# A change to a kernel

A Trainium2 kernel in raw Bass. Each change is traced through the code before it is run; then its result is given, and at the end why.

## The inputs

From the reference program:

~~~python
D_MODEL = 1024
BATCH = 1
SEQ = 1024
DEPTH = 1
DEC_BATCH = 8
DEC_SEQ = 8
PAST_LEN = 4096
PAGE_SIZE = 128
HG_HEADS = 4
HG_DIM = 128
HG_WIDTH = HG_HEADS * HG_DIM
HG_CHUNK = 64
LB_FLOOR = 1e-30
S5_GROUP = 16
S5_GROUPS = 32
S5_WIDTH = S5_GROUP * S5_GROUPS
S5_STATE = 64
NSA_HEADS = 8
NSA_KV = 2
NSA_REP = NSA_HEADS // NSA_KV
HEAD_DIM = 64
NSA_WIDTH = NSA_HEADS * HEAD_DIM
CMP_LEN = 32
CMP_STRIDE = 16
CMP_HIDDEN = 128
SEL_BLOCK = 64
SEL_TOPN = 16
SEL_QBLK = 64
WINDOW = 512
WIN_QBLK = 128
N_BUCKETS = 32
MAX_DIST = 128
N_BRANCH = 3
BR_WIDTH = 512
D_FF = -(-8 * D_MODEL // (3 * 256)) * 256
KV_W = NSA_KV * HEAD_DIM
IN_SPLITS = (HG_WIDTH, HG_WIDTH, HG_WIDTH, HG_WIDTH, S5_WIDTH, NSA_WIDTH, KV_W, KV_W, KV_W, KV_W, KV_W, KV_W, 3 * NSA_HEADS, D_MODEL, D_MODEL, D_MODEL)
N_IN = sum(IN_SPLITS)
IN_OFFSETS = tuple(sum(IN_SPLITS[:i + 1]) for i in range(len(IN_SPLITS) - 1))
NEG = -1e30
FORCE = 1e9
F32 = jnp.float32
~~~

The reference program's inputs, by name, type and shape:

~~~text
x_prompt: float32 [1, 1024, 1024]
x_sample: float32 [8, 8, 1024]
cache_nsa_kv: float32 [1, 320, 128, 4, 2, 64]
cache_win_kv: float32 [1, 8, 512, 2, 2, 64]
state_hgrn: float32 [1, 8, 4, 128, 128]
state_s5_re: float32 [1, 8, 32, 64]
state_s5_im: float32 [1, 8, 32, 64]
page_table: int32 [8, 32]
norm_mix: float32 [1, 1024]
w_in: float32 [1, 1024, 6936]
hg_lb_logits: float32 [1, 512]
hg_out_norm: float32 [1, 128]
s5_a_re: float32 [1, 32, 64]
s5_a_im: float32 [1, 32, 64]
s5_log_dt: float32 [1, 32]
s5_b_re: float32 [1, 32, 64, 16]
s5_b_im: float32 [1, 32, 64, 16]
s5_c_re: float32 [1, 32, 16, 64]
s5_c_im: float32 [1, 32, 16, 64]
s5_d: float32 [1, 512]
s5_w_glu: float32 [1, 512, 512]
nsa_qk_norm: float32 [1, 4, 64]
cmp_pe: float32 [1, 2, 32, 64]
cmp_w1: float32 [1, 2, 2048, 128]
cmp_w2: float32 [1, 2, 128, 64]
rel_bias: float32 [32, 8]
w_branch: float32 [1, 3, 512, 1024]
w_out: float32 [1, 1024, 1024]
norm_ffn: float32 [1, 1024]
w_gate_up: float32 [1, 1024, 5632]
w_down: float32 [1, 2816, 1024]
~~~

## The kernel

This version passes the check below. Parts that the changes do not touch are left out, as marked.

~~~python
import concourse.bass as bass
from concourse import mybir
from contextlib import ExitStack, contextmanager
import numpy as np
F32 = mybir.dt.float32
I32 = mybir.dt.int32
ACT = mybir.ActivationFunctionType
ALU = mybir.AluOpType
AX = mybir.AxisListType
P = 128
BANK = 512
D = 1024
KD = D // P
TP = 1024
SB, ST = 8, 8
T = TP + SB * ST
PAST = 4096
# ... lines 18 to 20 left out
HD = 64
NH, NG, NR = 8, 2, 4
# ... lines 23 to 25 left out
NTOK = 2328
TOK_CHUNK = NTOK // 6
C_SU, C_HI, C_NQ, C_KV, C_NGATE = 0, 512, 1024, 1536, 2304
R_HQ, R_HF, R_HG, R_GATES = 0, 512, 1024, 1536
NQKV = 512 + 768
STRIP = 2048
STRIP_AT = 1023
SKEW = STRIP + NH * ST
N_BUCKETS, MAX_DIST, WINDOW = 32, 128, 512
CMP_HID, CMP_STRIDE, CMP_LEN = 128, 16, 32
# ... lines 36 to 44 left out
R32 = mybir.dt.float32r
# ... lines 46 to 49 left out
    pe.matmul(out, w_lo, x_hi, start=first, stop=False)
    pe.matmul(out, w_hi, x_lo, start=False, stop=False)
    return pe.matmul(out, w_hi, x_hi, start=False, stop=last)
class GateWeights:
    def __init__(self, nc, ctx, new_sem):
        self.last_feat = new_sem("last_feat")
        self.token_hi = ctx.enter_context(nc.sbuf_tensor("wt_hi", [P, 2, KD, TOK_CHUNK], R32))
        at = nc.sbuf_base - 4 * 2 * KD * TOK_CHUNK
        shape, n = [P, 2, KD, P], 4 * 2 * KD * P
        assert 2 * n <= 4 * 2 * KD * TOK_CHUNK
        self.w = nc.alloc_sbuf_tensor_at("gw", shape, F32, offset=at)
        self.lo = nc.alloc_sbuf_tensor_at("gw_lo", shape, R32, offset=at)
        self.hi = nc.alloc_sbuf_tensor_at("gw_hi", shape, R32, offset=at + n)
# ... lines 63 to 73 left out
def project_stage(nc, gates, w_gates, x_t, g_mix, x, x_lo, x_hi, w_feat, w_tok, feat_out, tok_out, a_re, a_im, log_dt, b_in, c_in, d_in, h0_in, ident_in, s5_rows, h_prompt, h_sample):
# ... lines 75 to 80 left out
    with ExitStack() as ctx:
        new_sem = ctx.enter_context(stage_semaphores(nc))
        sb = lambda name, shape: ctx.enter_context(nc.sbuf_tensor("np_" + name, shape, F32))
        sb_r = lambda name, shape: ctx.enter_context(nc.sbuf_tensor("np_" + name, shape, R32))
        sem = lambda name, ahead=0: new_sem("np_" + name, ahead)
        rstd = sb("rstd", [P, T])
        sq = sb("sq", [P, 2, T])
# ... lines 88 to 109 left out
        ident = sb("ident", [P, P])
        h_end_p = sb("h_end_p", [P, 2, NPR, 1])
        h_end_s = sb("h_end_s", [P, 2, NPR, SB])
        ps = ctx.enter_context(nc.psum_tensor("np_ps", [P, 8, BANK], F32))
# ... lines 114 to 124 left out
        x_in, gain_in, ones_set, squared, sq_used = [sem(f"x_in{k}") for k in range(KD)], sem("gain_in"), sem("ones_set"), sem("squared"), sem("sq_used")
# ... lines 126 to 135 left out
        S = {n: sem("s_" + n) for n in
             ("par_in tab_in rows_in grouped u_tr u_copied step_set exp_in exp_done sin_in sin_done w_set wt_tr wt_copied ca_set k_mm k_copied toep_zero toep_in "
              "x_mm x_copied h_set y_mm y_sum gelu y_tr y_copied stored h_stored").split()}
        NF = w_feat.shape[0]
        NT = w_tok.shape[0]
# ... lines 141 to 152 left out
        def _(sp):
# ... lines 154 to 162 left out
            def load_rows(q):
                stored = NTL * (1 if (q + 1) * QW <= TOK_CHUNK else 2)
                for r in range(RING):
                    sp.wait_ge(t_out[r], 16 * len(range(r, stored, RING)))
                if q >= 1:
                    sp.wait_ge(S["grouped"], 2 * q)
                cols = slice(q * QW, (q + 1) * QW)
                sp.dma_start(rows_in, tok_out[0:TP, cols].rearrange("(c s) n -> c s n", s=SC)).then_inc(S["rows_in"], 16)
                sp.dma_start(small_rows, tok_out[TP:T, cols].rearrange("(c s) n -> c s n", s=SC)).then_inc(S["rows_in"], 16)
# ... lines 172 to 698 left out
ENG = mybir.EngineType
def page_ids(nc, table, at, n, engine, n_pages):
    _, ids = nc.values_load_multi_w_load_instructions(table[0:1, at:at + n], engines=(engine,), min_val=0, max_val=n_pages - 1,
                                                      skip_runtime_bounds_check_because="every transfer checks its own address")
    return ids
class CompressWeights:
    TOP = 229344 - 4 * (2 * 16 * CMP_HID + 2 * 16)
    def __init__(self, nc, new_sem):
        def at(name, shape, offset, dt=F32):
            return nc.alloc_sbuf_tensor_at("cw_" + name, shape, dt, offset=offset)
        n = 4 * 2 * 16 * CMP_HID
        self.w1 = at("w1", [P, 2, 16, CMP_HID], self.TOP)
        self.w1_lo = at("w1_lo", [P, 2, 16, CMP_HID], self.TOP, R32)
        self.pe_cols = at("pe_cols", [P, 2, 16], self.TOP + n)
        self.loaded = new_sem("cw_loaded")
# ... lines 714 to 719 stand in the diff
        R2, NB = 2 * NH * ST, PAST // CMP_STRIDE - 1
        self.table = sb("table", [1, SB * PAST // P], I32)
        self.ident = sb("ident", [P, P])
        self.rep = sb("rep", [R2, R2])
        self.pick = sb("pick", [R2, NH])
        self.gates_in = sb("gates_in", [R2, SB // 2, 3 * NH])
        self.q_diag = sb("q_diag", [P, SB, NH * ST])
        self.new_k = sb("new_k", [P, 2, SB * ST])
        self.near = sb("near", [R2, 264])
        self.win_bias = sb("win_bias", [R2, WINDOW + ST])
        self.cmp_bias = sb("cmp_bias", [R2, NB])
# ... lines 731 to 737 stand in the diff
    NCHK = PAST // CMP_STRIDE
    NPG = PAST // P
    PU = TP // 256
    PCHK = TP // CMP_STRIDE
    RAW = NCHK + 2
    NB = NCHK - 1
# ... lines 744 to 752 left out
    units = [NU if b < SB else PU for b, s in steps]
    groups = [n // 2 for n in units]
    before = [sum(groups[:k]) for k in range(NST + 1)]
# ... lines 756 to 770 left out
    with ExitStack() as ctx:
# ... lines 772 to 808 stand in the diff
        rows_in, rows_stored = [sem(f"rows_in{n}") for n in range(3)], [sem(f"rows_stored{n}") for n in range(3)]
# ... lines 810 to 812 left out
        ctx.enter_context(nc.allow_non_contiguous_dma(reason="small strided tables, once"))
# ... lines 814 to 820 stand in the diff
            sp.wait_ge(table_in, 16)
            def load_rows(t):
                t0, tn = TILES[t]
                if t >= 3:
                    sp.wait_ge(rows_stored[t % 3], 32 * (t // 3))
                    sp.wait_ge(tr, nth[("rows", t - 3, 1)] + 1)
                sp.dma_start(rows[0:tn, t % 3].rearrange("p h d -> p (h d)"), tok[t0:t0 + tn, C_NQ:C_NQ + NQKV]).then_inc(rows_in[t % 3], 16)
            def load_gates(x):
                for h in range(2):
                    sp.dma_start(st.gates_in[h * R + x * ST:h * R + (x + 1) * ST], tok[TP:T, C_NGATE:C_NGATE + 24].rearrange("(b h q) x -> h q b x", h=2, q=ST)[h]).then_inc(tables_in, 16)
            def load_tables(h):
                sp.wait_ge(skewed_set, 32)
                at = slice(h * R, (h + 1) * R)
                def skewed_rows(w, lo, *dims):
                    return bass.AP(tensor=skewed.tensor, offset=skewed[w, R - ST + lo:R - ST + lo + 1].offset, ap=[[SKEW - 1, R], *dims])
                sp.dma_start(st.near[at], skewed_rows(0, STRIP_AT - 256, [1, 264])).then_inc(tables_in, 16)
                sp.dma_start(st.win_bias[at], skewed_rows(1, STRIP_AT - WINDOW, [1, WINDOW + ST])).then_inc(tables_in, 16)
                lo = STRIP_AT - (PAST - (CMP_LEN - 1)) + CMP_STRIDE * CMP_FAR
                sp.dma_start(st.cmp_bias[at, CMP_FAR:].unsqueeze(2), skewed_rows(0, lo, [CMP_STRIDE, NB - CMP_FAR], [1, 1])).then_inc(tables_in, 16)
            def load_queries():
                sp.wait_ge(turned_stored, 16 * NTL)
                sp.wait_ge(pad_set, 2)
                for h in range(NH):
                    g = h // NR
# ... lines 845 to 858 stand in the diff
                        load_rows(2 * b - 1)
                    if u == 14 and 2 <= b and 2 * b < NTL:
                        load_rows(2 * b)
                    if u == 8 and b == 1:
                        for dst, src in ((st.rep[:], rep_in), (st.pick[:], pick_in)):
# ... lines 864 to 870 left out
            for u in range(PU):
                sp.wait_ge(paired_set, NU * SB + u - SLOTS + 1)
                sp.dma_start(pages[:, u], tok[u * 256:(u + 1) * 256, C_KV:C_KV + 256].rearrange("(p t) c -> p t c", t=2)).then_inc(unit_in[u], 16)
# ... lines 874 to 889 left out
        def _(pool):
            pool.memset(eps[:], EPS)
            pool.memset(raw_hi[:, :, :, :, NCHK:RAW].bitcast(F32), 0.0)
            pool.memset(raw_lo[:, :, :, :, NCHK:RAW].bitcast(F32), 0.0).then_inc(pad_set, 1)
            def store_rows(t):
# ... lines 895 to 898 left out
                pool.dma_start(qkv[t0:t0 + tn, :], r).then_inc(rows_stored[t % 3], 16)
# ... lines 900 to 910 stand in the diff
                        store_rows(2 * b - 2)
                if b == 0:
# ... lines 913 to 919 stand in the diff
            for g in range(NG):
                act.dma_start(k_norm[g * HD:(g + 1) * HD], qk_norm[1:2, :].rearrange("o d -> d o")).then_inc(const_in, 16)
            act.dma_start(buckets[:], rel_ext).then_inc(hot_in[0], 16)
            for n in range(2):
                act.dma_start(hot[:, n], HOT[:, n * BANK:(n + 1) * BANK]).then_inc(hot_in[n], 16)
            def gelu(k):
# ... lines 926 to 932 stand in the diff
                    act.wait_ge(out_mm, k - 1)
                act.activation(hid[:, k % 2, :, 0:n], ps[:, 4 + k % 2, 0:2 * n].rearrange("p (g i) -> p g i", g=2), ACT.Gelu_apprx_tanh, bias=hid_bias[:, k % 2:k % 2 + 1]).then_inc(gelu_done, 1)
            def keys_of(k):
                b = steps[k][0]
                return kt_all[:, b] if b < SB else kp[:]
            def square(k):
# ... lines 939 to 941 left out
                act.activation(sq[:, 0:16 * units[k]], keys_of(k), ACT.Square).then_inc(squared, 1)
            def take_root(k):
                n = 16 * units[k]
# ... lines 945 to 947 left out
                act.activation(rt[:, 0:n], ps[:, 6, NCHK:NCHK + n], ACT.Sqrt, bias=eps[:, 0:1]).then_inc(root, 1)
# ... lines 949 to 960 left out
            def skew_strips(w):
                for n in range(2):
                    act.wait_ge(strip_stored[n], 16 * (NSTRIP // 4) * (w + 1))
                rows_of = bass.AP(tensor=skewed.tensor, offset=skewed[w, R - ST:R - ST + 1].offset, ap=[[ST * (SKEW - 1), NH], [SKEW, ST], [1, STRIP]])
                act.dma_start(rows_of, strips[w].unsqueeze(1).to_broadcast([NH, ST, STRIP])).then_inc(skewed_set, 16)
# ... lines 966 to 974 stand in the diff
                if 3 <= i < NST + 3 and steps[i - 3][1] == 0:
                    square(i - 3)
                for m in range(groups[i] if i < NST else 0):
# ... lines 978 to 982 left out
                    for g in range(2):
                        last = act.activation(raw_hi[:, i % 2, g, :, 32 * m:32 * m + 32].rearrange("p j (u c) -> p u j c", u=2),
                                              ps[:, at % 4, :].rearrange("p (u g c j) -> p u g j c", u=2, g=2, c=16)[:, :, g], ACT.Copy)
# ... lines 986 to 1002 left out
            act.wait_ge(copied, 16 * (NH + 1))
# ... lines 1004 to 1010 stand in the diff
                    pe.wait_ge(taken, n - 3)
                return n % 4
            def turn(k, m):
                b, s = steps[k]
                pe.wait_ge(paired_set, NU * b + 2 * m + 2)
                x = bank_for(("unit", k, m))
                for u in range(2):
                    for g in range(2):
                        last = pe.transpose(ps[:, x, (2 * u + g) * P:(2 * u + g + 1) * P],
                                            paired[:, 2 * m + u, 2 * s + g].rearrange("p t d -> p (t d)"), ident[:])
# ... lines 1021 to 1033 left out
            def out(k):
                b, s = steps[k]
                n = 16 * units[k]
                if k == 0:
                    pe.wait_ge(const_in, N_CONST)
                pe.wait_ge(gelu_done, k + 1)
                if k >= 2:
                    pe.wait_ge(out_copied, k - 1)
                if s == 0:
                    for g in range(2):
                        last = pe.matmul(ps[g * HD:(g + 1) * HD, 6, 0:n], w2[:, 0], hid[:, 0, g, 0:n], start=True, stop=True)
                else:
                    for c in range((n + P - 1) // P):
                        w = min(P, n - c * P)
                        for g in range(2):
                            last = pe.matmul(ps[0:w, 7, (2 * c + g) * HD:(2 * c + g + 1) * HD], hid[:, 1, g, c * P:c * P + w], w2[:, 1], start=True, stop=True)
                last.then_inc(out_mm, 1)
            def variance(k):
# ... lines 1052 to 1062 stand in the diff
            for k in range(NST + 3):
                if k >= NST:
# ... lines 1065 to 1070 left out
                n = 16 * units[k]
                if k < 2:
                    pe.wait_ge(w1_split, k + 1)
                pe.wait_ge(taken, nth[("unit", k, groups[k] - 1)] + 1)
                if k >= 2:
                    pe.wait_ge(gelu_done, k - 1)
# ... lines 1077 to 1093 left out
        def _(dve):
            def copy_out(k):
# ... lines 1096 to 1098 left out
                if s == 0:
                    if k >= 2:
                        dve.wait_ge(root, k // 2)
                    dve.tensor_copy(kt_all[:, b] if b < SB else kp[:], ps[:, 6, 0:n]).then_inc(out_copied, 1)
                elif b < SB:
                    dve.tensor_copy(v_all[:, b].rearrange("p c d -> p (c d)"), ps[:, 7, 0:2 * P]).then_inc(out_copied, 1)
# ... lines 1105 to 1136 left out
            def take_rows(t):
# ... lines 1138 to 1140 left out
                for x, (h0, hn) in enumerate(((0, 4), (4, 2))):
                    at = nth[("rows", t, x)]
                    dve.wait_ge(tr, at + 1)
                    dve.tensor_copy(turned[:, h0:h0 + hn, 0:tn], ps[:, at % 4, 0:hn * P].rearrange("p (h t) -> p h t", t=P)[:, :, 0:tn]).then_inc(taken, 1)
            def take_strip(n):
                at = nth[("strip", n)]
                dve.wait_ge(tr, at + 1)
# ... lines 1148 to 1157 stand in the diff
                    at = nth[("unit", i, m)]
                    dve.wait_ge(hi_set, before[i] + m + 1)
# ... lines 1160 to 1171 left out
                    if m == min(5, n_groups - 1):
                        if i >= 2:
                            copy_out(i - 2)
# ... lines 1175 to 1180 stand in the diff
                    if i < NST + 2:
                        copy_out(i - 2)
                    if i - 4 < NST and steps[i - 4][1] == 0:
                        normalise(i - 4)
def sample_attention_stage(nc, cache, win_cache, qkv, overlap_in, st, out_t):
    NB = PAST // CMP_STRIDE - 1
    NPG = PAST // P
    NS = PAST // 64 + 1
# ... lines 1189 to 1196 left out
    with ExitStack() as ctx:
        new_sem = ctx.enter_context(stage_semaphores(nc))
        sb = lambda name, shape, dt=F32: ctx.enter_context(nc.sbuf_tensor("sa_" + name, shape, dt))
        sem = lambda name, ahead=0: new_sem("sa_" + name, ahead)
# ... lines 1201 to 1212 left out
        gates = sb("gates", [R2, NP2, 3])
# ... lines 1214 to 1220 left out
        rep, pick, ident, table = st.rep, st.pick, st.ident, st.table
        gates_in, q_diag, new_k, near, win_bias, cmp_bias, kt_all, v_all = st.gates_in, st.q_diag, st.new_k, st.near, st.win_bias, st.cmp_bias, st.cmp_kt, st.cmp_v
        overlap = sb("overlap", [P, 2, NS])
        ps = ctx.enter_context(nc.psum_tensor("sa_ps", [P, 8, BANK], F32))
# ... lines 1225 to 1228 left out
        turned, copied = sem("turned"), sem("copied")
        sc_mm, sc_taken = sem("sc_mm"), sem("sc_taken")
        cs_neg, cs_exp, cs_norm, cpt_tr, cpt_copied = (sem(n) for n in "cs_neg cs_exp cs_norm cpt_tr cpt_copied".split())
        blk_mm, blk_copied, oc_taken, rep_mm, rep_copied = (sem(n) for n in "blk_mm blk_copied oc_taken rep_mm rep_copied".split())
        ws_neg, ws_exp, ow_mm, ow_taken = (sem(n) for n in "ws_neg ws_exp ow_mm ow_taken".split())
        sel_neg, sel_exp, os_part, out_set, ot_tr, ot_copied, stored = (sem(n) for n in "sel_neg sel_exp os_part out_set ot_tr ot_copied stored".split())
        block = ctx.enter_context(nc.Block())
        ctx.enter_context(nc.allow_non_contiguous_dma(reason="small strided tables, once"))
        NT = NPG // 4 + 1
# ... lines 1238 to 1250 left out
        def _(sp):
            for p in range(NP2):
# ... lines 1253 to 1256 left out
                for n in range(NCK):
                    for h in range(2):
# ... lines 1259 to 1262 left out
                        ids = page_ids(nc, table, (2 * p + h) * NPG + 4 * n, 3, ENG.SP, cache.shape[0])
# ... lines 1264 to 1266 left out
        def _(pool):
            for p in range(NP2):
                for n in range(NCK):
                    if p >= 2:
                        pool.wait_ge(os_part, (p - 2) * NT + n + 1)
                    for h in range(2):
                        ids = page_ids(nc, table, (2 * p + h) * NPG + 4 * n, 4, ENG.Pool, cache.shape[0])
# ... lines 1274 to 1598 left out
class GluInputs:
    NK = 4
    TOP = 229344 - 4 * (2 * KD * T + P)
    def __init__(self, nc, new_sem):
        self.act_in = nc.alloc_sbuf_tensor_at("tr_act_in", [P, 2, KD, T], F32, offset=self.TOP)
        self.act_in_r = nc.alloc_sbuf_tensor_at("tr_act_in_r", [P, 2, KD, T], R32, offset=self.TOP)
        self.ident = nc.alloc_sbuf_tensor_at("tr_ident", [P, P], F32, offset=self.TOP + 4 * 2 * KD * T)
        flat = self.act_in[:].rearrange("p s k t -> p (s k t)")
        part = lambda k, n: flat[:, k * T:k * T + n]
        self.y = self.act_in[:, 0, self.NK:2 * self.NK]
        self.rows = part(KD, len(TILES) * 512).rearrange("p (n c) -> p n c", c=512)
        self.w = part(KD + 6, self.NK * 512).rearrange("p (k n) -> p k n", n=512)
        self.loaded = new_sem("glu_loaded")
        self.last_rows = new_sem("last_rows")
# ... lines 1613 to 1616 left out
def prompt_attention_stage(nc, ahead, ahead_in, heads_t, qkv, tok, copies, copies_w, kt_cmp, v_cmp, ident_in, out_rows):
    NT = TP // P
# ... lines 1619 to 1621 left out
    with ExitStack() as ctx:
        new_sem = ctx.enter_context(stage_semaphores(nc))
        sb = lambda name, shape: ctx.enter_context(nc.sbuf_tensor("pa_" + name, shape, F32))
# ... lines 1625 to 1629 left out
        v_all = sb("v_all", [P, 3, NT, P])
        vc = sb("vc", [NB, P])
        ident = sb("ident", [P, P])
# ... lines 1633 to 1638 left out
        gates = sb("gates", [P, NT, 3, NH])
# ... lines 1640 to 1642 left out
        ps = ctx.enter_context(nc.psum_tensor("pa_ps", [P, 8, BANK], F32))
        S = {n: new_sem("pa_" + n) for n in
             ("keys_in values_in gates_in gate_exp sel_mm win_mm sel_neg win_neg exp_done pt_tr pt_copied o_mm o_read tile_set passed anyc k_zero k_hi k_split q_hi q_split").split()}
# ... lines 1646 to 1651 left out
        def at(n):
            return n // NT, ORDER[n % NT]
# ... lines 1654 to 1770 left out
        def _(act):
# ... lines 1772 to 1795 left out
            for h in range(NH):
                for n in range(h * NT, (h + 1) * NT):
# ... lines 1798 to 1808 left out
                    act.activation(s_win[:, n % 2, 0:nw], s_win[:, n % 2, 0:nw], ACT.Exp, bias=c[:, 1:2], accum_out=c[:, 6:7]).then_inc(S["exp_done"], 1)
                    act.activation(s_win[:, n % 2, 5 * P:5 * P + NB], s_win[:, n % 2, 5 * P:5 * P + NB], ACT.Exp, bias=c[:, 2:3], accum_out=c[:, 4:5]).then_inc(S["exp_done"], 1)
            copy_probs(NH * NT - 1)
        @block.vector
        def _(dve):
# ... lines 1814 to 1830 left out
            def bias_and_max(n):
# ... lines 1832 to 1836 left out
                table, far_w = tables[:, h % 2], far[:, h % 2]
# ... lines 1838 to 1881 left out
            for h in range(NH):
                for n in range(h * NT, (h + 1) * NT):
# ... lines 1884 to 1886 left out
                    if n % NT == NT // 2 + 1 and h + 1 < NH:
# ... lines 1888 to 1894 stand in the diff
    LEVELS = 7
    OWN = 3
    NEED = 8
    with ExitStack() as ctx:
        new_sem = ctx.enter_context(stage_semaphores(nc))
        sb = lambda name, shape: ctx.enter_context(nc.sbuf_tensor("hg_" + name, shape, F32))
# ... lines 1901 to 1922 left out
        ident = sb("ident", [P, P])
        own = sb("own", [SB * ST, SB])
        ones = sb("ones", [P, P])
        ps = ctx.enter_context(nc.psum_tensor("hg_ps", [P, 8, BANK], F32))
# ... lines 1927 to 1929 left out
        CHUNKS = 3 * KD // NHG
        gw_in, g_out = [new_sem("hg_gw_in0"), new_sem("hg_gw_in1", 16)], [new_sem("hg_g_out0"), new_sem("hg_g_out1")]
        gw_split, g_mm, g_copied = new_sem("hg_gw_split", 1), new_sem("hg_g_mm", 6), new_sem("hg_g_copied", 3)
        g_free = new_sem("hg_g_free", 2)
        assert nc.sbuf_base <= ahead_weights.TOP
        S = {n: new_sem("hg_" + n, 1 if n in ahead else 0) for n in
# ... lines 1936 to 1947 left out
        def _(sp):
            for dst, src in ((lb[:, 0], lb_logits), (gain[:], out_gain), (ident[:], ident_in)):
                sp.dma_start(dst, src).then_inc(S["const_in"], 16)
            sp.dma_start(masks[:], masks_in).then_inc(S["stored"], 16)
            sp.dma_start(own[:], own_in).then_inc(S["state_stored"], 16)
            def load_gate_weights(h, m):
                sp.wait_ge(g_mm, h * (3 * CHUNKS) + (3 * (m + 1)))
                sp.sem_inc(S["passed"], 1)
                sp.dma_start(gw[:, m % 2], w_gates[h * CHUNKS + m]).then_inc(gw_in[m % 2], 16)
            sp.wait_ge(gates.last_feat, 32)
            def head(h, more):
                sp.wait_ge(S["raw_used"], h * 3 + 1)
                sp.sem_inc(S["passed"], 1)
                for n, row in enumerate((R_HQ, R_HF, R_HG)):
                    sp.dma_start(raw[:, n], feat[bass.ds(h * P + row, P), :]).then_inc(S["raw_in"], 16)
# ... lines 1963 to 1966 left out
                sp.dma_start(v[:, 0:NTL], tok[0:TP, bass.ds(h * P + C_HI, P)].rearrange("(n p) c -> p n c", p=P)).then_inc(S["v_in"], 16)
                sp.dma_start(v[0:SB * ST, NTL], tok[TP:T, bass.ds(h * P + C_HI, P)]).then_inc(S["v_in"], 16)
                sp.wait_ge(S["s_new_set"], h + 1)
                sp.sem_inc(S["passed"], 1)
                sp.dma_start(state0[:], state_in[:, bass.ds(h, 1)].rearrange("b o d v -> (o d) b v")).then_inc(S["state_in"], 16)
                if not more:
                    ahead_weights.load(sp, *ahead_in)
                for m in range(2, CHUNKS + more):
                    load_gate_weights(h, m)
# ... lines 1976 to 1981 stand in the diff
        def _(pool):
            pool.memset(ones[:], 1.0).then_inc(S["ones_set"], 1)
            def split_weights(h, m):
                s = m % 2
                pool.wait_ge(gw_in[s], h * (16 * CHUNKS // 2) + 16 * (m // 2 + s))
                pool.sem_inc(S["passed"], 1)
                pool.tensor_copy(gw_hi[:, s], gw[:, s])
                pool.drain()
                pool.tensor_tensor(gw_lo[:, s], gw[:, s], gw_hi[:, s], ALU.subtract).then_inc(gw_split, 1)
            def head(h, more):
                for m in range(CHUNKS):
                    s = m % 2
                    if m + 1 < CHUNKS + more:
# ... lines 1995 to 2000 stand in the diff
                head(h, 1)
            head(NHG - 1, 0)
        @block.scalar
        def _(act):
            act.wait_ge(S["lb_sub"], 1)
            act.activation(lb[:, 1], lb[:, 1], ACT.Exp).then_inc(S["lb_exp"], 1)
            def copy_gates(h, first, last):
                for m, c in (divmod(n, 3) for n in range(first, last)):
                    s, (a, z) = m % 2, THIRDS[c]
                    if c == 0:
                        act.wait_ge(g_free, h * CHUNKS + (m + 1))
                    act.wait_ge(g_mm, h * (3 * CHUNKS) + (3 * m + c + 7))
                    act.activation(g_stage[:, s, a:z], ps[:, 5 + c, 0:z - a], ACT.Copy).then_inc(g_copied, 1)
# ... lines 2014 to 2019 left out
            def head(h, more):
# ... lines 2021 to 2025 left out
                for n in range(3):
                    act.wait_ge(S["tr"], h * 3 + (n + 1))
                    if n < 2:
                        act.activation(k_rows[:, 4 * n:4 * n + 4].rearrange("p a d -> p (a d)"), ps[:, n, :], ACT.Copy).then_inc(S["rows_copied"], 1)
                    else:
                        act.activation(k_rows[0:SB * ST, NTL], ps[0:SB * ST, 2, 0:P], ACT.Copy).then_inc(S["rows_copied"], 1)
# ... lines 2032 to 2035 left out
                if more:
                    copy_gates(h, LAST, LAST + 1)
                act.wait_ge(S["var_set"], h + 1)
# ... lines 2039 to 2050 stand in the diff
            copy_gates(0, 0, 2)
            with act.Fori(0, NHG - 1) as h:
                head(h, True)
            head(NHG - 1, False)
        @block.tensor
        def _(pe):
            def gate_pieces(h, first, last):
                for m, c in (divmod(n, 3) for n in range(first, last)):
                    s, (a, z) = m % 2, THIRDS[c]
                    if c == 0:
                        pe.wait_ge(gw_split, h * CHUNKS + (m + 1))
                    pe.wait_ge(g_copied, h * (3 * CHUNKS) + (3 * m + c + 1))
# ... lines 2063 to 2065 left out
            def head(h, more):
                gate_pieces(h, 0, AT_START)
                pe.wait_ge(S["const_in"], 48)
# ... lines 2069 to 2102 left out
                pe.wait_ge(S["state_in"], h * 16 + 16)
# ... lines 2104 to 2113 left out
                if more:
                    gate_pieces(h, 3 * CHUNKS - 1, 3 * CHUNKS)
                pe.wait_ge(S["sq_done"], h * 3 + 3)
                pe.wait_ge(S["o_copied"], h + 2)
                for n, (a, z) in enumerate(COLS):
                    last = pe.matmul(ps[:, (3, 4, 2)[n], 0:z - a], ones[:], rstd[:, a:z], start=True, stop=True)
# ... lines 2120 to 2125 stand in the diff
        @block.vector
        def _(dve):
            dve.wait_ge(S["const_in"], 48)
# ... lines 2129 to 2162 left out
            with dve.Fori(0, NHG) as h:
# ... lines 2164 to 2170 left out
                dve.drain().then_inc(S["raw_used"], 3)
                dve.tensor_tensor(q_pre[:], q[:], f[:], ALU.mult)
                dve.drain().then_inc(S["level_set"], 1)
                for n in range(LEVELS):
# ... lines 2175 to 2178 left out
                    shape = [P, m >> (n + 1), 2 ** n]
# ... lines 2180 to 2195 left out
                dve.tensor_tensor(v_own[:], v[0:SB * ST, NTL:NTL + 1].to_broadcast([SB * ST, SB, P]), own[:].unsqueeze(2).to_broadcast([SB * ST, SB, P]), ALU.mult).then_inc(S["v_own_set"], 1)
                dve.wait_ge(S["u_mm"], h + 1)
                dve.wait_ge(S["state_in"], h * 16 + 16)
# ... lines 2199 to 2226 left out
def trunk_stage(nc, glu, x_t, feat, a_t, c_rows, c_t, w_branch, w_out, w_gu, w_down, g_ffn, x1_t, y_t):
    with ExitStack() as ctx:
        new_sem = ctx.enter_context(stage_semaphores(nc))
        sb = lambda name, shape, dt=F32: ctx.enter_context(nc.sbuf_tensor("tr_" + name, shape, dt))
        sem = lambda name, ahead=0: new_sem("tr_" + name, ahead)
        act_in, act_in_r, ident, NK = glu.act_in, glu.act_in_r, glu.ident, glu.NK
# ... lines 2233 to 2237 left out
        ps = ctx.enter_context(nc.psum_tensor("tr_ps", [P, 8, BANK], F32))
# ... lines 2239 to 2248 left out
        ssq, sq = wide[:, 21], wide[:, 22:24]
# ... lines 2250 to 2263 left out
        const_in, rows_in, c_in, br_in = sem("const_in"), sem("rows_in"), sem("c_in"), sem("a_in")
# ... lines 2265 to 2355 left out
        def _(pe):
# ... lines 2357 to 2414 left out
            for h in range(2):
# ... lines 2416 to 2420 left out
                first = 0
                if h == 0:
# ... lines 2423 to 2433 left out
                    first = 1
# ... lines 2435 to 2540 left out
        def _(dve):
# ... lines 2542 to 2631 left out
            dve.wait_ge(const_in, 16)
# ... lines 2633 to 2693 left out
def build_program(nc, i, o):
    def scratch(name, *shape):
        return nc.dram_tensor(name, shape, F32, kind="Internal").ap()
    feat = scratch("proj_feat", R_GATES + 3 * D, T)
    tok = scratch("proj_tok", T, NTOK)
# ... lines 2699 to 2704 left out
    cmp_kt = scratch("cmp_kt", P, TP // CMP_STRIDE - 1)
    cmp_v = scratch("cmp_v", TP // CMP_STRIDE - 1, P)
    attn_rows = scratch("attn_rows", TP, 512)
    hgrn_t = scratch("hgrn_t", 512, T)
# ... lines 2709 to 2726 stand in the diff
    with stage_semaphores(nc) as new_sem:
        glu = GluInputs(nc, new_sem)
        prompt_attention_stage(nc, glu, (s5_rows, i["s5_w_glu"], i["ident"]), heads_t, qkv, tok, copies, copies_w, cmp_kt, cmp_v, i["ident"], attn_rows)
        trunk_stage(nc, glu, i["x_t"], feat, hgrn_t, attn_rows, sample_t, i["w_branch"], i["w_out"], i["w_gate_up"], i["w_down"], i["g_ffn"], x1_t, o["y_t"])
# ... lines 2731 to 2736 left out
def shape_constants():
    f4 = np.float32
    dist = STRIP_AT - np.arange(STRIP)
    onehot = np.zeros((N_BUCKETS + 1, 2, STRIP), f4)
    for w in range(2):
        bad = (dist < 0) | ((dist >= WINDOW) if w else False)
        onehot[rel_buckets(dist), w, np.arange(STRIP)] = 1
        onehot[:, w, bad] = 0
        onehot[N_BUCKETS, w, bad] = NEG
# ... lines 2746 to 2751 left out
    levels = np.zeros((P, 7, P // 2), f4)
# ... lines 2753 to 2781 left out
    at = np.cumsum([0] + widths)
# ... lines 2783 to 2835 left out
~~~

## The check

Each version is built for the chip and then run in the instruction-level simulator with its race detector on. The run must end, and the outputs must be finite and agree with the reference within bounds. A version can fail by a data race, a semaphore race, a deadlock, NaN or inf, wrong values, a read of memory that it has not written, or a refusal by the build. The simulator fills memory that was never written with NaN and refuses most reads of bytes that still belong to an earlier tile.

## Change 1, to the kernel above

~~~diff
--- before.py
+++ after.py
@@ -714,6 +714,26 @@
     def load(self, engine, w1_in, pe_in):
         for dst, src in ((self.w1[:], w1_in), (self.pe_cols[:], pe_in)):
             engine.dma_start(dst, src).then_inc(self.loaded, 16)
+class CompressFirst:
+    PAIRED = 42080
+    W1_HI = PAIRED + 4 * PAST // 256 * 8 * HD
+    PAGES = 102528
+    SLOTS = PAST // 512
+    def __init__(self, nc, new_sem):
+        at = nc.alloc_sbuf_tensor_at
+        self.ident = at("st_ident_first", [P, P], F32, offset=17536)
+        self.paired = at("cc_paired", [P, PAST // 256, 4, 2, HD], F32, offset=self.PAIRED)
+        self.w1_hi = at("cc_w1_hi", [P, 2, 16, CMP_HID], R32, offset=self.W1_HI)
+        self.pages = at("cc_pages", [P, self.SLOTS, 2, 256], F32, offset=self.PAGES)
+        self.ids = at("cc_first_ids", [1, PAST // P], I32, offset=self.PAGES + 4 * self.SLOTS * 512)
+        self.ids_in, self.ident_read = new_sem("cc_ids_in"), new_sem("cc_ident_read")
+        self.unit_in, self.paired_set = [new_sem(f"cc_unit_in{u}") for u in range(self.SLOTS)], new_sem("cc_paired_set")
+        self.pe_done, self.w1_hi_set = new_sem("cc_pe_done"), new_sem("cc_w1_hi_set")
+    def load_unit(self, engine, cache, ids, u):
+        for j in range(2):
+            engine.dma_start(self.pages[64 * j:64 * j + 64, u % self.SLOTS], cache[ids[j]].rearrange("(p t) c -> p t c", t=2)[:, :, 0:256]).then_inc(self.unit_in[u % self.SLOTS], 16)
+    def pair(self, pool, u):
+        return pool.tensor_copy(self.paired[:, u], self.pages[:, u % self.SLOTS].rearrange("p t (s d) -> p s t d", d=HD)).then_inc(self.paired_set, 1)
 class SampleTables:
     def __init__(self, nc, ctx):
         sb = lambda name, shape, dt=F32: ctx.enter_context(nc.sbuf_tensor("st_" + name, shape, dt))
@@ -731,7 +751,7 @@
         self.cmp_kt = sb("cmp_kt", [P, SB, PAST // CMP_STRIDE])
         self.cmp_v = sb("cmp_v", [P, SB, 2, P])
 CMP_FAR = 192
-def compress_stage(nc, cache, page_table, tok, weights, w2_in, qk_norm, mean_in, ident_in, rep_in, pick_in, rel_ext, onehot,
+def compress_stage(nc, cache, page_table, tok, weights, cc, w2_in, qk_norm, mean_in, ident_in, rep_in, pick_in, rel_ext, onehot,
                    win_cache, st, kt_out, v_out, rows_out, qkv, heads_t, strips, skewed, copies, copies_w, win_p, win_s):
     NU = PAST // 256
     SLOTS = NU // 2
@@ -772,37 +792,39 @@
         new_sem = ctx.enter_context(stage_semaphores(nc))
         sb = lambda name, shape, dt=F32: ctx.enter_context(nc.sbuf_tensor("cc_" + name, shape, dt))
         sem = lambda name: new_sem("cc_" + name)
-        pages = sb("pages", [P, SLOTS, 2, 256])
-        paired = sb("paired", [P, NU, 4, 2, HD])
+        pages, paired, w1_hi = cc.pages, cc.paired, cc.w1_hi
+        assert nc.sbuf_base == cc.PAIRED
+        sb("first", [P, NU * 8 * HD + 2 * 16 * CMP_HID])
+        hid = sb("hid", [P, 2, 2, NCHK])
+        row_sq = sb("row_sq", [P, 12, HD])
+        turned = sb("turned", [P, 6, P])
+        sq = sb("sq", [P, NCHK])
+        assert nc.sbuf_base <= cc.PAGES
+        sb("pages_at", [P, (cc.PAGES - nc.sbuf_base) // 4 + SLOTS * 512])
         raw_hi = sb("raw_hi", [P, 2, 2, 8, RAW], R32)
         raw_lo = sb("raw_lo", [P, 2, 2, 8, RAW], R32)
-        w1_hi = sb("w1_hi", [P, 2, 16, CMP_HID], R32)
         w2 = sb("w2", [P, 2, HD])
         hid_bias = sb("hid_bias", [P, 2])
-        hid = sb("hid", [P, 2, 2, NCHK])
         k_norm = sb("k_norm", [P, 1])
         mean = sb("mean", [P, P])
         eps = sb("eps", [P, 1])
-        sq = sb("sq", [P, NCHK])
         rt = sb("rt", [P, NCHK])
         kp = sb("kp", [P, PCHK])
         vp = sb("vp", [PCHK, P])
         rows = sb("rows", [P, 3, NHD, HD])
-        row_sq = sb("row_sq", [P, 12, HD])
         ssq = sb("ssq", [P, 12])
         rstd = sb("rstd", [P, 12])
         gain = sb("gain", [P, 4, HD])
-        turned = sb("turned", [P, 6, P])
         buckets = sb("buckets", [N_BUCKETS + 1, NH])
         hot = sb("hot", [N_BUCKETS + 1, 2, BANK])
         strip_out = sb("strip_out", [NH, 2, BANK])
         assert nc.sbuf_base <= weights.TOP
-        w1, w1_lo, pe_cols = weights.w1, weights.w1_lo, weights.pe_cols
-        ident, table, kt_all, v_all = st.ident, st.table, st.cmp_kt, st.cmp_v
+        w1, w1_lo = weights.w1, weights.w1_lo
+        ident, table, kt_all, v_all = cc.ident, st.table, st.cmp_kt, st.cmp_v
         ps = ctx.enter_context(nc.psum_tensor("cc_ps", [P, 8, BANK], F32))
-        ident_read, const_in, gain_in, table_in, pe_done, hid_bias_set = (sem(n) for n in "ident_read const_in gain_in table_in pe_done hid_bias_set".split())
-        w1_hi_set, w1_split, pad_set = sem("w1_hi_set"), sem("w1_split"), sem("pad_set")
-        unit_in, paired_set = [sem(f"unit_in{u}") for u in range(SLOTS)], sem("paired_set")
+        const_in, gain_in, table_in, hid_bias_set = (sem(n) for n in "const_in gain_in table_in hid_bias_set".split())
+        w1_split, pad_set = sem("w1_split"), sem("pad_set")
+        unit_in, paired_set = cc.unit_in, cc.paired_set
         tr, hi_set, taken = sem("tr"), sem("hi_set"), sem("taken")
         hid_mm, gelu_done, out_mm, out_copied = sem("hid_mm"), sem("gelu_done"), sem("out_mm"), sem("out_copied")
         squared, var_mm, root, normed, stored = sem("squared"), sem("var_mm"), sem("root"), sem("normed"), sem("stored")
@@ -814,7 +836,7 @@
         block = ctx.enter_context(nc.Block())
         HOT = onehot.rearrange("b w m -> b (w m)")
         N_CONST = 16 * 4
-        first_rows = {(0, 12): 0, (1, 0): 1, (1, 6): 2}
+        first_rows = {(1, 0): 1, (1, 6): 2}
         @block.sync
         def _(sp):
             sp.dma_start(table[:], page_table).then_inc(table_in, 16)
@@ -845,14 +867,13 @@
                     sp.dma_start(st.q_diag[HD * g:HD * (g + 1), :, h * ST:(h + 1) * ST], heads_t[h * HD:(h + 1) * HD, TP:T].rearrange("d (b q) -> d b q", q=ST)).then_inc(tables_in, 16)
                 for w, row in enumerate((4 * P, 5 * P)):
                     sp.dma_start(st.new_k[:, w], heads_t[row:row + P, TP:T]).then_inc(tables_in, 16)
-            for b in range(SB):
+            load_rows(0)
+            for b in range(1, SB):
                 for u in range(NU):
                     if u % 4 == 0:
                         ids = page_ids(nc, table, b * NPG + 2 * u, 8, ENG.SP, cache.shape[0])
-                    if b or u >= SLOTS:
-                        sp.wait_ge(paired_set, NU * b + u - SLOTS + 1)
-                    for j in range(2):
-                        sp.dma_start(pages[64 * j:64 * j + 64, u % SLOTS], cache[ids[2 * (u % 4) + j]].rearrange("(p t) c -> p t c", t=2)[:, :, 0:256]).then_inc(unit_in[u % SLOTS], 16)
+                    sp.wait_ge(paired_set, NU * b + u - SLOTS + 1)
+                    cc.load_unit(sp, cache, ids[2 * (u % 4):2 * (u % 4) + 2], u)
                     if (b, u) in first_rows:
                         load_rows(first_rows[b, u])
                     if u == 10 and 2 <= b and 2 * b - 1 < NTL:
@@ -900,11 +921,11 @@
                 pool.wait_ge(taken, nth[("rows", t, 1)] + 1)
                 pool.dma_start(heads_t[:, t0:t0 + tn].rearrange("(a p) t -> p a t", p=P), turned[:, :, 0:tn]).then_inc(turned_stored, 16)
             for b in range(SB + 1):
-                for u in range(units[2 * b]):
+                for u in range(SLOTS if b == 0 else 0, units[2 * b]):
                     pool.wait_ge(unit_in[u % SLOTS], 32 * (2 * b + u // SLOTS + 1) if b < SB else 32 * 2 * SB + 16)
                     if b >= 1:
                         pool.wait_ge(tr, nth[("unit", 2 * b - 1, u // 2)] + 1)
-                    pool.tensor_copy(paired[:, u], pages[:, u % SLOTS].rearrange("p t (s d) -> p s t d", d=HD)).then_inc(paired_set, 1)
+                    cc.pair(pool, u)
                     if u == 0 and 2 <= b and 2 * b - 3 < NTL:
                         store_rows(2 * b - 3)
                     if u == NU - 1 and 1 <= b and 2 * b - 2 < NTL:
@@ -913,7 +934,6 @@
                     pool.memset(st.q_diag[:], 0.0).then_inc(pad_set, 1)
         @block.scalar
         def _(act):
-            act.dma_start(ident[:], ident_in).then_inc(ident_read, 16)
             for dst, src in ((w2[:], w2_in), (mean[:], mean_in)):
                 act.dma_start(dst, src).then_inc(const_in, 16)
             act.dma_start(gain[:], qk_norm.unsqueeze(0).to_broadcast([P, 4, HD])).then_inc(gain_in, 16)
@@ -926,7 +946,7 @@
                 n = 16 * units[k]
                 act.wait_ge(hid_mm, k + 1)
                 if k == 0:
-                    act.wait_ge(pe_done, 1)
+                    act.wait_ge(cc.pe_done, 2)
                     act.activation(hid_bias[:], ps[:, 7, 0:2], ACT.Copy).then_inc(hid_bias_set, 1)
                     act.wait_ge(hid_bias_set, 1)
                 if k >= 2:
@@ -966,9 +986,6 @@
             def load_hot(n):
                 act.wait_ge(tr, nth[("strip", n - 2)] + 1)
                 act.dma_start(hot[:, n % 2], HOT[:, n * BANK:(n + 1) * BANK]).then_inc(hot_in[n % 2], 16)
-            act.wait_ge(weights.loaded, 32)
-            for s in range(2):
-                act.activation(w1_hi[:, s], w1[:, s], ACT.Copy).then_inc(w1_hi_set, 1)
             for i in range(NST + 4):
                 if 2 <= i < NST + 2:
                     gelu(i - 2)
@@ -1004,7 +1021,7 @@
             act.wait_ge(skewed_set, 32)
         @block.tensor
         def _(pe):
-            pe.wait_ge(ident_read, 16)
+            pe.wait_ge(cc.ident_read, 16)
             def bank_for(what):
                 n = nth[what]
                 if n >= 4:
@@ -1052,11 +1069,6 @@
                 n = 16 * units[k]
                 pe.wait_ge(squared, k // 2 + 1)
                 pe.matmul(ps[:, 6, NCHK:NCHK + n], mean[:], sq[:, 0:n], start=True, stop=True).then_inc(var_mm, 1)
-            pe.wait_ge(weights.loaded, 32)
-            for s in range(2):
-                for j in range(16):
-                    last = pe.matmul(ps[:, 7, s:s + 1], w1[:, s, j], pe_cols[:, s, j:j + 1], start=(j == 0), stop=(j == 15))
-            last.then_inc(pe_done, 1)
             for m in range(groups[0]):
                 turn(0, m)
             pe.wait_ge(pad_set, 1)
@@ -1148,10 +1160,11 @@
                 if n >= 2:
                     dve.wait_ge(strip_stored[n % 2], 16 * (n // 2))
                 dve.tensor_copy(strip_out[:, n % 2], ps[0:NH, at % 4, :]).then_inc(taken, 1)
-            dve.wait_ge(pe_done, 1)
-            for s in range(2):
-                dve.wait_ge(w1_hi_set, s + 1)
+            def split_weights(s):
+                dve.wait_ge(cc.pe_done, s + 1)
+                dve.wait_ge(cc.w1_hi_set, s + 1)
                 dve.tensor_tensor(w1_lo[:, s], w1[:, s], w1_hi[:, s], ALU.subtract).then_inc(w1_split, 1)
+            split_weights(0)
             for i in range(NST + 5):
                 n_groups = groups[i] if i < NST else 0
                 for m in range(n_groups):
@@ -1175,6 +1188,7 @@
                         if i >= 4 and steps[i - 4][1] == 0:
                             normalise(i - 4)
                 if i == 0:
+                    split_weights(1)
                     dve.wait_ge(gain_in, 16)
                     dve.tensor_scalar(gain[:, 0], gain[:, 0], HD ** -0.5, None, ALU.mult)
                 if i >= NST:
@@ -1888,7 +1902,7 @@
                         queries_lo(h + 1)
             finish(NH * NT - 1)
 LB_FLOOR = 1e-30
-def hgrn_stage(nc, gates, ahead_weights, ahead_in, feat, tok, x_lo, x_hi, w_gates, lb_logits, out_gain, state_in, masks_in, ident_in, own_in, out_t, state_p, state_s):
+def hgrn_stage(nc, gates, ahead_weights, ahead_in, cc, cache, page_table, feat, tok, x_lo, x_hi, w_gates, lb_logits, out_gain, state_in, masks_in, ident_in, own_in, out_t, state_p, state_s):
     NHG = 4
     NTL = TP // P
     HALF = P // 2
@@ -1976,6 +1990,15 @@
             with sp.Fori(0, NHG - 1) as h:
                 head(h, 2)
             head(NHG - 1, 0)
+            sp.wait_ge(S["raw_used"], NHG * 3 + 1)
+            sp.dma_start(cc.ids[:], page_table[0:1, 0:PAST // P]).then_inc(cc.ids_in, 16)
+            sp.wait_ge(cc.ids_in, 16)
+            for u in range(2 * cc.SLOTS):
+                if u % 4 == 0:
+                    ids = page_ids(nc, cc.ids, 2 * u, 8, ENG.SP, cache.shape[0])
+                if u >= cc.SLOTS:
+                    sp.wait_ge(cc.paired_set, u - cc.SLOTS + 1)
+                cc.load_unit(sp, cache, ids[2 * (u % 4):2 * (u % 4) + 2], u)
             sp.wait_ge(S["stored"], 16 * (NHG + 1))
             sp.wait_ge(S["state_stored"], 16 * (2 * NHG + 1))
         @block.gpsimd
@@ -1995,6 +2018,10 @@
                         split_weights(h, m + 1)
                     pool.wait_ge(g_copied, h * (3 * CHUNKS) + (3 * m + 6))
                     pool.dma_start(feat[bass.ds(h * (CHUNKS * P) + (R_GATES + m * P), P), :], g_stage[:, s]).then_inc(g_out[s], 16)
+                    if not more and m == CHUNKS - 1:
+                        for u in range(cc.SLOTS):
+                            pool.wait_ge(cc.unit_in[u], 32)
+                            cc.pair(pool, u)
                     pool.wait_ge(g_out[s], h * (16 * CHUNKS // 2) + 16 * (m // 2 + 1))
                     pool.sem_inc(g_free, 1)
             with pool.Fori(0, NHG - 1) as h:
@@ -2039,12 +2066,17 @@
                 act.activation(rstd[:], rstd[:], ACT.Sqrt).then_inc(S["root"], 1)
                 if not more:
                     copy_gates(h, LAST, LAST + 1)
+                    act.dma_start(cc.ident[:], ident_in).then_inc(cc.ident_read, 16)
                 act.wait_ge(S["s_new_set"], h + 2)
                 act.dma_start(state_p[bass.ds(h, 1)].rearrange("o d v -> (o d) v"), states[:, NTL]).then_inc(S["state_stored"], 16)
                 act.dma_start(state_s[:, bass.ds(h, 1)].rearrange("b o d v -> (o d) b v"), s_new[:]).then_inc(S["state_stored"], 16)
                 if more:
                     forget_gates(h + 1)
                     copy_gates(h + 1, 0, 2)
+                else:
+                    act.wait_ge(ahead_weights.loaded, 32)
+                    for n in range(2):
+                        act.activation(cc.w1_hi[:, n], ahead_weights.w1[:, n], ACT.Copy).then_inc(cc.w1_hi_set, 1)
                 act.wait_ge(S["out_set"], h + 1)
                 act.dma_start(out_t[bass.ds(h * P, P), :], o[:]).then_inc(S["stored"], 16)
             forget_gates(0)
@@ -2120,6 +2152,12 @@
                 last.then_inc(S["ssq_mm"], 1)
                 if not more:
                     gate_pieces(h, 3 * CHUNKS - 1, 3 * CHUNKS)
+                    pe.wait_ge(g_copied, 3 * CHUNKS * NHG + 3)
+                    pe.wait_ge(ahead_weights.loaded, 32)
+                    for n in range(2):
+                        for j in range(16):
+                            last = pe.matmul(ps[:, 7, n:n + 1], ahead_weights.w1[:, n, j], ahead_weights.pe_cols[:, n, j:j + 1], start=(j == 0), stop=(j == 15))
+                        last.then_inc(cc.pe_done, 1)
             with pe.Fori(0, NHG - 1) as h:
                 head(h, True)
             head(NHG - 1, False)
@@ -2709,18 +2747,18 @@
     s5_rows = scratch("s5_rows", T, 512)
     x1_t = scratch("x1_t", D, T)
     with stage_semaphores(nc) as new_sem:
-        weights = CompressWeights(nc, new_sem)
+        weights, first = CompressWeights(nc, new_sem), CompressFirst(nc, new_sem)
         with ExitStack() as ctx:
             x, x_lo = overlaid(nc, ctx, "tokens", [P, KD, T])
             x_hi = ctx.enter_context(nc.sbuf_tensor("tokens_hi", [P, KD, T], R32))
             gates = GateWeights(nc, ctx, new_sem)
             project_stage(nc, gates, i["w_gates"], i["x_t"], i["g_mix"], x, x_lo, x_hi, i["w_feat"], i["w_tok"], feat, tok, i["s5_a_re"], i["s5_a_im"], i["s5_log_dt"], i["s5_b"], i["s5_c"], i["s5_d"],
                           i["s5_h0"], i["ident"], s5_rows, o["s5_p"], o["s5_s"])
-            hgrn_stage(nc, gates, weights, (i["cmp_w1"], i["cmp_pe"]), feat, tok, x_lo, x_hi, i["w_gates"], i["lb_logits"], i["hg_gain"], i["hg_state"], i["levels"], i["ident"], i["own"],
+            hgrn_stage(nc, gates, weights, (i["cmp_w1"], i["cmp_pe"]), first, i["cache"], i["page_table"], feat, tok, x_lo, x_hi, i["w_gates"], i["lb_logits"], i["hg_gain"], i["hg_state"], i["levels"], i["ident"], i["own"],
                        hgrn_t, o["hg_p"], o["hg_s"])
         with ExitStack() as ctx:
             st = SampleTables(nc, ctx)
-            compress_stage(nc, i["cache"], i["page_table"], tok, weights, i["cmp_w2"], i["qk_norm"], i["head_mean"], i["ident"],
+            compress_stage(nc, i["cache"], i["page_table"], tok, weights, first, i["cmp_w2"], i["qk_norm"], i["head_mean"], i["ident"],
                            i["rep"], i["head_pick"], i["rel_ext"], i["onehot"], i["win_cache"], st, cmp_kt, cmp_v,
                            o["kv_rows"], qkv, heads_t, strips, skewed, copies, copies_w, o["win_p"], o["win_s"])
             sample_attention_stage(nc, i["cache"], i["win_cache"], qkv, i["overlap"], st, sample_t)
~~~

### Trace

1. The hunks in order.
- `CompressFirst`: fixed-address views `ident` at 17536, `paired` at 42080, `w1_hi` behind it, `pages` at 102528, `ids` behind the pages, and outer semaphores.
- `compress_stage` takes `cc`, and its SBUF layout is rearranged.
- Compress SP drops the loads of sample 0 and issues `load_rows(0)` first. Pool pairs sample 0 from u = 8.
- Compress ACT drops the ident load and the `w1_hi` copies. PE drops the positional matmuls. DVE splits w1 in two calls.
- `hgrn_stage`: SP loads ids and 16 units, Pool pairs 8, ACT loads ident and fills `w1_hi`, PE computes the bias columns in bank 7.
- `build_program` passes the new objects.

2. Addresses. `SampleTables` adds 1024+512+512+32+384+2048+512+1056+2080+1020+8192+8192 = 25564 bytes, 25568 with the 1020 rounded up. `assert nc.sbuf_base == cc.PAIRED` then needs a base of 42080-25568 = 16512. Is that the real base? `tokens` takes 34816 (to 51328), `tokens_hi` 34816 (to 86144), and `wt_hi` 24832 (to 110976). `gw_hi` ends at 86144+16384 = 102528, which is exactly `PAGES`. Two independent constants give the same base. `st.table` then ends at 17536, so `st_ident_first` covers exactly the bytes of `st.ident`, and sample attention finds them filled.

3. Compress layout. `first` is (8192+4096)*4 = 49152 and ends at 91232. Then `hid` 4096, `row_sq` 3072, `turned` 3072 and `sq` 1024 reach 102496, within 102528. `pages_at` takes (8+4096)*4 = 16416, to 118912. The two raw tensors add 66048: 184960. The remaining tensors add 512+8+4+512+4+1024+256+512+15360+48+48+1024+32+4096+4096 = 27536, with NHD = 1280/64 = 20: 212496. `weights.TOP` is 229344-16512 = 212832. Rounding the small tensors to 32 bytes adds 112, giving 212608. The assertion holds with 224 bytes to spare.

4. Who still uses those bytes during hgrn? `paired` 42080..74848 lies in both token tensors. `w1_hi` 74848..91232 lies in `tokens_hi` and in `gw`/`gw_lo`. CHUNKS = 6, so a head has 18 gate pieces. Pool pairs only after `pool.wait_ge(g_copied, h * (3 * CHUNKS) + (3 * m + 6))`, with h=3, m=5: 54+21 = 75. The semaphore starts at 3 and gains 72, total 75. Every gate piece is copied, hence every gate matmul is finished, and the token tensors are dead.

5. ACT issues the ident DMA after `copy_gates(h, LAST, LAST + 1)`. `LAST` is defined in left-out lines; PE holds piece 3*CHUNKS-1 for the matching place. That copy waits for g_mm 54+15+2+7 = 78, and 6+72 = 78. The wait stands on ACT's sequencer ahead of both the ident DMA and the `w1_hi` writes. Pool's split of the last weights precedes PE through `gw_split`, so those are also behind it.

6. `pages` 102528..118912 and `ids` to 119040 pass the end of `wt_hi` at 110976 and cover the first 8064 bytes of hgrn's own tensors. Which tensors are there is in left-out lines. `raw`, three rows of T, would span 13056 bytes. The SP waits `raw_used` for 4*3+1 = 13. `head` waits h*3+1, so the start value is 1, and DVE adds 3 per head for 4 heads. At 13 the last `raw` is consumed, in the same sense that lets `head` overwrite it. No printed line contradicts this placement.

7. Unit counts. SP issues u=0..7 at once: two DMAs each, `unit_in[u]` = 32. Pool waits 32 and pairs, so `paired_set` runs 1..8. For u=8 SP waits 1, for u=15 waits 8. The second pair of DMAs into a slot starts only after the slot is read and after its 32 was met, so no mixed counts arise. `ids` is read at 0, 8, 16, 24, eight each: 32 entries. In compress, Pool u=8 waits 32*(0+1+1) = 64, `paired_set` becomes 9, and SP for b=1, u=0 waits 16-8+1 = 9. Middle trip b=4, u=5: SP waits 62, with slot 5 last paired as unit 61, count 62. Pool then waits 32*9 = 288, the ninth fill. For b=8, 32*16+16 = 528 is the extra single prompt DMA. These agree.

8. Could Pool pairing before its last `g_free` increment close a cycle? ACT's final `g_free` wait is 18+5+1 = 24, and 2+22 earlier increments reach it without the last two. Pool waits on SP, which waits on DVE's early drain in head 3. SP has already issued that head's loads. No edge leads back to Pool's late increments.

9. PE in hgrn: after its last piece it waits for g_copied 75, which means bank 7 has been emptied by ACT, and for `loaded` 32, from the load in the last SP `head`. The two groups run one after another. The second start clears the bits of the bank, not its data, as the Trainium skill's PSUM page states, so finished column 0 survives. The printed ssq matmuls use banks 3, 4 and 2.

10. Does column data in bank 7 survive to compress? `ps` fills all eight banks in each stage, so the address is the same. Compress uses banks 0-3 for turns, 4-5 for hidden and 6 for variance. The first bank-7 write is `out(1)`, after `pe.wait_ge(gelu_done, k + 1)`, while `gelu(0)` reads the columns behind `cc.pe_done` 2. Written before read, and read before overwritten.

11. The w1 split. `w1_lo[:, s]` overwrites `w1[:, s]`. PE's fp32 reads of slice s end at `pe_done` s+1 and ACT's at `w1_hi_set` s+1, and DVE waits for both. PE step 0 waits w1_split 1, issued before the loop. Step 1 waits 2, issued when DVE leaves i=0, whose groups need only unit-0 transposes and copies. PE's step-0 products do not read the second split, which waits only for `cc.pe_done` 2 and `cc.w1_hi_set` 2.

12. Removed waits. ACT's `weights.loaded` wait guarded only the removed copies. PE still waits `cc.ident_read` 16 before any transpose. `load_rows(0)` has no prerequisite since `if t >= 3` is false, and its consumers wait on `rows_in`. Pool's start at u=SLOTS leaves exactly eight pairs for b=0, and `turn(0, m)` at m=3 waits 8, all supplied by hgrn.

13. Weighing: the riskiest new access is the page and id DMA into live hgrn space, closed by `sp.wait_ge(S["raw_used"], NHG * 3 + 1)` on the condition that `raw` lies first. Next is the bank-7 hand-over, closed by `cc.pe_done` 2. The printed counts and byte sums all agree, so the forecast is that the check is met, with the hidden tensor order as the remaining doubt.

Verdict before the run: it passes the check (chance of passing: 80 in 100).

### Result

The version read memory that it had not written, or went out of bounds.

~~~text
RuntimeError: Attempt to read data for psum tensor cc_ps (id: 3) accessed memory that's potentially conflicting with
  - hg_ps (line 1940, 
~~~

## Trying a fix

The message, cut off after `hg_ps (line 1940, `, says a read through `cc_ps` meets bytes still belonging to `hg_ps`. The change moved the positional matmuls into `hgrn_stage`, where they write columns 0 and 1 of bank 7 through `hg_ps`. Compress ACT still reads `ps[:, 7, 0:2]`, now through `cc_ps`, which no longer writes them. Equal addresses and `cc.pe_done` 2 do not transfer ownership. The columns must leave PSUM inside hgrn. A shared SBUF view fits at `PAGES - 32` = 102496: compress reserves it through `pages_at`, and in hgrn it is the tail of `gw_hi`, dead after `pe_done` 2. The same slip appears in `ident`: hgrn fills `st_ident_first`, while sample attention reads `st.ident`. It must read the view that was written.

~~~diff
--- before.py
+++ after.py
@@ -730,4 +730,6 @@
         self.unit_in, self.paired_set = [new_sem(f"cc_unit_in{u}") for u in range(self.SLOTS)], new_sem("cc_paired_set")
         self.pe_done, self.w1_hi_set = new_sem("cc_pe_done"), new_sem("cc_w1_hi_set")
+        self.hid_bias = at("cc_hid_bias", [P, 2], F32, offset=self.PAGES - 32)
+        self.hid_bias_set = new_sem("cc_hid_bias_set")
     def load_unit(self, engine, cache, ids, u):
         for j in range(2):
@@ -800,10 +802,10 @@
         turned = sb("turned", [P, 6, P])
         sq = sb("sq", [P, NCHK])
-        assert nc.sbuf_base <= cc.PAGES
+        assert nc.sbuf_base <= cc.PAGES - 32
         sb("pages_at", [P, (cc.PAGES - nc.sbuf_base) // 4 + SLOTS * 512])
         raw_hi = sb("raw_hi", [P, 2, 2, 8, RAW], R32)
         raw_lo = sb("raw_lo", [P, 2, 2, 8, RAW], R32)
         w2 = sb("w2", [P, 2, HD])
-        hid_bias = sb("hid_bias", [P, 2])
+        hid_bias = cc.hid_bias
         k_norm = sb("k_norm", [P, 1])
         mean = sb("mean", [P, P])
@@ -823,5 +825,5 @@
         ident, table, kt_all, v_all = cc.ident, st.table, st.cmp_kt, st.cmp_v
         ps = ctx.enter_context(nc.psum_tensor("cc_ps", [P, 8, BANK], F32))
-        const_in, gain_in, table_in, hid_bias_set = (sem(n) for n in "const_in gain_in table_in hid_bias_set".split())
+        const_in, gain_in, table_in = (sem(n) for n in "const_in gain_in table_in".split())
         w1_split, pad_set = sem("w1_split"), sem("pad_set")
         unit_in, paired_set = cc.unit_in, cc.paired_set
@@ -947,7 +949,5 @@
                 act.wait_ge(hid_mm, k + 1)
                 if k == 0:
-                    act.wait_ge(cc.pe_done, 2)
-                    act.activation(hid_bias[:], ps[:, 7, 0:2], ACT.Copy).then_inc(hid_bias_set, 1)
-                    act.wait_ge(hid_bias_set, 1)
+                    act.wait_ge(cc.hid_bias_set, 1)
                 if k >= 2:
                     act.wait_ge(out_mm, k - 1)
@@ -2078,4 +2078,6 @@
                     for n in range(2):
                         act.activation(cc.w1_hi[:, n], ahead_weights.w1[:, n], ACT.Copy).then_inc(cc.w1_hi_set, 1)
+                    act.wait_ge(cc.pe_done, 2)
+                    act.activation(cc.hid_bias[:], ps[:, 7, 0:2], ACT.Copy).then_inc(cc.hid_bias_set, 1)
                 act.wait_ge(S["out_set"], h + 1)
                 act.dma_start(out_t[bass.ds(h * P, P), :], o[:]).then_inc(S["stored"], 16)
@@ -2759,4 +2761,5 @@
         with ExitStack() as ctx:
             st = SampleTables(nc, ctx)
+            st.ident = first.ident
             compress_stage(nc, i["cache"], i["page_table"], tok, weights, first, i["cmp_w2"], i["qk_norm"], i["head_mean"], i["ident"],
                            i["rep"], i["head_pick"], i["rel_ext"], i["onehot"], i["win_cache"], st, cmp_kt, cmp_v,
~~~

The bias columns are now read through `hg_ps`, which wrote them, and reach compress through one SBUF view. `sq` ends at 102496, so the 32-byte gap suffices exactly. ACT's new wait closes no cycle: PE needs `g_copied` 75 and `loaded` 32, both already supplied when ACT arrives. Sample attention reads the written identity view. The remaining risk is a hidden hgrn tensor under the pages or a further aliased read; the printed arithmetic outweighs it. Chance of passing: 85 in 100.

The patched version passed the check.

The run confirms that both hand-overs pass the check; it was not run on a chip. The bias patch cures the refused read; the `st.ident` hunk only changes the handle for the same bytes, and no run tested it alone. "must leave PSUM inside hgrn" is too strong: handing compress the `hg_ps` handle may be another way (not run). Head 3's `out_t` store now waits behind `pe_done` 2. The constant 17536 still lacks an assertion of its own; `assert nc.sbuf_base == cc.PAIRED` pins it only while the sizes and the order in `SampleTables` stay as they are.

## Why change 1 failed

The rule is in the stated check: most reads of bytes that still belong to an earlier tensor are refused, whatever their address and semaphores. Before the change, compress PE wrote the positional sums through its own `ps` and compress ACT read them through that same tensor. The first bank-7 write left in compress is `out(1)`, which waits for `gelu_done` 2, after the read in `gelu(0)`.

On a chip the original should give the same numbers (not run). Both tensors are `[P, 8, BANK]` in F32, which is all 16 KiB of a partition. `pe_done` orders the read after the matmuls, and the Trainium skill's PSUM page says that data persists. Only the checker objects.

The trace in hindsight. Step 10 reached the exact spot and closed it wrongly. It argued that "`ps` fills all eight banks in each stage, so the address is the same" and ended "Written before read". The stated check also asks which tensor owns the bytes. Its own finding that `out(1)` is the first bank-7 write in compress shows that nothing had been written under the reader's tensor. Step 13 repeats the error where it calls the hand-over "closed by `cc.pe_done` 2": that semaphore orders the read but does not change the owner.

Step 2 made the same error for SBUF: "sample attention finds them filled". The separate tensor `st.ident` is one that no printed line writes any more. That is likely a second refusal, later in the run; no run showed it, because the patched version mends both at once. By address the identity would be right on a chip too (not run).

The recounts of bytes and semaphore values in steps 2, 3 and 7 hold.

To carry over. When work moves into an earlier stage, list each result that crosses the boundary and check that its reader uses the very tensor handle that was written. A matching address and a correct semaphore do not satisfy this simulator's ownership check.
